# A change to a kernel

A Trainium2 kernel in Tile. Each change is traced through the code before it is run; then its result is given, and at the end why.

## The inputs

From the reference program:

~~~python
D_MODEL = 1024
BATCH = 1
SEQ = 1024
DEPTH = 2
GRID_W = 64
CTX_LEN = 256
EPS = 1e-6
NEG_INF = -1e30
N_MOD = 6
N_EVEN = (DEPTH + 1) // 2
N_ODD = DEPTH // 2
POOL_WINDOWS = (2, 4, 8, 16)
N_POOL_GROUPS = len(POOL_WINDOWS)
POOL_GROUP_DIM = D_MODEL // 8
POOL_WIDTH = N_POOL_GROUPS * POOL_GROUP_DIM
HEAD_DIM = 64
N_Q_HEADS = D_MODEL // 128
N_KV_HEADS = N_Q_HEADS // 4
GQA_GROUP = N_Q_HEADS // N_KV_HEADS
ATTN_WIDTH = N_Q_HEADS * HEAD_DIM
KV_WIDTH = N_KV_HEADS * HEAD_DIM
WINDOW = 128
ATTN_BLOCK = 128
ROPE_BASE = 10000.0
ROPE_FREQS = HEAD_DIM // 4
Q_END = POOL_WIDTH + ATTN_WIDTH
IN_EVEN = Q_END + 2 * KV_WIDTH
MIX_EVEN = POOL_WIDTH + ATTN_WIDTH
CHUNK = 128
N_SGU_GROUPS = 8
SGU_WIDTH = D_MODEL
SGU_GROUP_DIM = SGU_WIDTH // N_SGU_GROUPS
D_FF = 128 * ((8 * D_MODEL // 3 + 127) // 128)
CONV_W = 3
kernel_name = "hybrid_pool_swa_sgu_convffn_ctxprefix"
f32 = jnp.float32
_first_inputs = setup_inputs
_narrow_inputs = setup_inputs
~~~

The reference program's inputs, by name, type and shape:

~~~text
x: float32 [1, 1024, 1024]
c: float32 [1, 1024]
ctx: float32 [1, 256, 1024]
c_ctx: float32 [1024]
w_ada: float32 [2, 1024, 6144]
b_ada: float32 [2, 6144]
g_mix_pre: float32 [2, 1024]
g_mix_post: float32 [2, 1024]
g_ffn_pre: float32 [2, 1024]
g_ffn_post: float32 [2, 1024]
w_in_even: float32 [1, 1024, 1280]
w_pool: float32 [1, 4, 128, 128]
pool_scale: float32 [1, 512]
attn_sink: float32 [1, 8]
w_out_even: float32 [1, 1024, 1024]
w_in_odd: float32 [1, 1024, 2048]
sgu_ln_g: float32 [1, 1024]
sgu_ln_b: float32 [1, 1024]
sgu_w: float32 [1, 8, 128, 128]
sgu_b: float32 [1, 8, 128]
w_out_odd: float32 [1, 1024, 1024]
w_ffn_up: float32 [2, 1024, 5632]
ffn_conv_w: float32 [2, 3, 5632]
ffn_conv_b: float32 [2, 5632]
w_ffn_down: float32 [2, 2816, 1024]
~~~

## The kernel

This version passes the check below. Parts that the changes do not touch are left out, as marked.

~~~python
from contextlib import ExitStack, nullcontext
import numpy as np
import concourse.bass as bass
import concourse.tile as tile
from concourse import mybir
from concourse._compat import with_exitstack
F32 = mybir.dt.float32
F32R = mybir.dt.float32r
BF16 = mybir.dt.bfloat16
AF = mybir.ActivationFunctionType
ALU = mybir.AluOpType
AX = mybir.AxisListType
P = 128
D = 1024
T = 1024
C = 256
KC = 8
HT = 512
NF = 22
EPS = 1e-6
_COLS = {}
def _layout():
    at = 0
    for name, n in (("c", 8), ("cc", 8), ("b_ada", 96), ("g_mp", 16), ("g_fp", 16), ("ps", 4), ("ln_g", 8),
                    ("sink", 8), ("edge", 64)):
        _COLS[name] = at
        at += n
    return at
NCOL = _layout()
@with_exitstack
def hybrid_block(ctx: ExitStack, tc: tile.TileContext, x, cx, cols_d, rows_d, cvw_d, rope_d, ident_d, mask_d, wada_a,
                 wada_b, win_e, wpool, wout_e, win_u, win_v, wst, sgu_rows, lnb_rows, wout_o, wup, wdn, out):
    nc = tc.nc
    V, A, G = nc.vector, nc.scalar, nc.gpsimd
    def stt(out, in0, scalar, in1, op0, op1):
        V.scalar_tensor_tensor(out=out, in0=in0, scalar=scalar, in1=in1, op0=op0, op1=op1)
    def tt(out, in0, in1, op):
        V.tensor_tensor(out=out, in0=in0, in1=in1, op=op)
    const = ctx.enter_context(tc.tile_pool(name="const", bufs=1))
    big = ctx.enter_context(tc.tile_pool(name="big", bufs=6))
    xp = ctx.enter_context(tc.tile_pool(name="xp", bufs=2))
    np_ = ctx.enter_context(tc.tile_pool(name="np", bufs=4))
    sm = ctx.enter_context(tc.tile_pool(name="sm", bufs=4))
    dram = ctx.enter_context(tc.tile_pool(name="dram", bufs=1, space=bass.MemoryType.DRAM))
    pd = ctx.enter_context(tc.tile_pool(name="pd", bufs=3, space=bass.MemoryType.PSUM))
    pm = ctx.enter_context(tc.tile_pool(name="pm", bufs=1, space=bass.MemoryType.PSUM))
    wp = ctx.enter_context(tc.tile_pool(name="wp", bufs=3))
    def slot(shape, dtype, name):
        return big.tile(shape, dtype, tag="hh", name=name)
    def ntmp(name, dtype=F32):
        return np_.tile([P, HT + 16], dtype, tag="n", name=name)
    def xtmp(name):
        return xp.tile([P, D], F32, tag="x", name=name)
    def bank(name):
        return pd.tile([P, HT], F32, tag="pd", name=name)
    def mbank(name):
        return pm.tile([P, HT], F32, tag="pm", name=name)
    def up_banks(es, name):
        pool = es.enter_context(tc.tile_pool(name=name, bufs=4, space=bass.MemoryType.PSUM))
        return lambda name: pool.tile([P, HT], F32, tag="pu", name=name)
    def halves(hf):
        return slice(hf * HT, (hf + 1) * HT)
    cols = const.tile([P, NCOL], F32, name="cols")
    nc.sync.dma_start(out=cols, in_=cols_d)
    def col(name, i=0, n=1):
        return cols[:, _COLS[name] + i:_COLS[name] + i + n]
    ident = const.tile([P, P], F32, name="ident")
    nc.sync.dma_start(out=ident, in_=ident_d)
    ones_r = const.tile([P, P], F32R, name="ones_r")
# ... lines 70 to 72 left out
    ones = ones_r.bitcast(F32)
    epsc = const.tile([P, 1], F32, name="epsc")
    V.memset(epsc, EPS)
    junk = const.tile([P, D], BF16, name="junk")
    res = [x] + [dram.tile([8, P, D], F32, name=f"x{i}d") for i in (1, 2, 3)] + [out]
    silc = const.tile([P, 8, 2], F32, name="silc")
    A.activation(out=silc[:, :, 0], in_=col("c", 0, 8), func=AF.Silu)
    A.activation(out=silc[:, :, 1], in_=col("cc", 0, 8), func=AF.Silu)
    def raw_tile(name):
        return wp.tile([P, HT], F32, tag="raw", name=name, bufs=4)
    def piece(src, name, ahead=True):
        with tc.high_priority() if ahead else nullcontext():
            raw = raw_tile("raw" + name)
            nc.sync.dma_start(out=raw, in_=src)
            parts = wp.tile([P, 2, HT], F32R, tag="hl", name="hl" + name)
            hi, lo = parts[:, 0, :], parts[:, 1, :]
            A.copy(out=hi, in_=raw)
            tt(lo, raw, hi.bitcast(F32), ALU.subtract)
        return hi, lo
    def three(ps, a, b, first, last, more=False):
        nc.tensor.matmul(ps, a[0], b[0], start=first, stop=False, skip_group_check=more)
        nc.tensor.matmul(ps, a[0], b[1], start=False, stop=False, skip_group_check=more)
        nc.tensor.matmul(ps, a[1], b[0], start=False, stop=last, skip_group_check=more)
    def chunk_weights(src, name, ahead=True):
        return [piece(src[:, i * HT:(i + 1) * HT], f"{name}{i}", ahead) for i in range(2)]
    def wk(w, k):
        return tuple(t[:, (k % 4) * P:(k % 4 + 1) * P] for t in w[k // 4])
    def feature_proj(ps, w, xs):
        for k in range(KC):
            three(ps, wk(w, k), xs(k), k == 0, k == KC - 1)
    def token_proj(pu, xs, src, kn, blocks, evac, name, dhs=(0, 1)):
        for dh in dhs:
            banks = [pu(f"{name}{dh}{b}") for b in blocks]
            for k in range(kn):
                w = piece(src(k)[:, halves(dh)], f"{name}{dh}{k}")
                for ps, b in zip(banks, blocks):
                    three(ps, tuple(t[:, b * P:(b + 1) * P] for t in xs(k)), w, k == 0, k == kn - 1)
            for ps, b in zip(banks, blocks):
                evac(ps, b, dh)
    def rms(ss, n, name):
        r = sm.tile([P, 4], F32, tag="r", name="r" + name)[:, :n]
        q = sm.tile([P, 4], F32, tag="rq", name="rq" + name)[:, :n]
        A.activation(out=r, in_=ss, func=AF.Abs_reciprocal_sqrt, scale=1.0 / D, bias=epsc)
        stt(q, r, -0.5 / D, r, ALU.mult, ALU.mult)
        stt(q, ss, D * EPS, q, ALU.add, ALU.mult)
        stt(r, q, 1.5, r, ALU.add, ALU.mult)
        return r
    def square_sum(src, acc, n=D):
        A.activation(out=junk[:, :n], in_=src, func=AF.Square, accum_out=acc)
    def hslots(name):
        return slot([P, KC, HT], F32R, "hi" + name), slot([P, KC, HT], F32R, "lo" + name)
    ada = const.tile([P, 2, 48], F32, name="ada")
    adm = const.tile([P, 8, 2, 2], F32, name="adm")
    gms = const.tile([P, 8, 2], F32, name="gms")
    gmod = const.tile([P, 2, 2, 8], F32, name="gmod")
    def ada_first(b, raws, on_dve=(2, 3,)):
        def w(k):
            return raws[k // 2][:, (k % 2) * HT:(k % 2 + 1) * HT]
# ... lines 131 to 158 left out
        stt(gms[:, ds], adm[:, ds, 1, :], 1.0, col("g_mp", 2 * b, 2).unsqueeze(2).broadcast_to([P, 2, 2]), ALU.add,
            ALU.mult)
    def ada_sum(i, short=False):
        acc = ntmp(f"aacc{i}")[:, :HT]
        for q in range(4):
            if short:
                ws = [raw_tile(f"as{i}_{q}{kk}") for kk in range(2)]
                for kk in range(2):
                    nc.sync.dma_start(out=ws[kk], in_=wada_b[i, q][:, halves(kk)])
            else:
                raw = xtmp(f"ar{i}_{q}")
                nc.sync.dma_start(out=raw, in_=wada_b[i, q])
                ws = [raw[:, halves(kk)] for kk in range(2)]
            for kk in range(2):
                k = 2 * q + kk
                w = ws[kk]
                if k == 0:
                    V.tensor_scalar(out=acc, in0=w, scalar1=silc[:, k, 0:1], scalar2=None, op0=ALU.mult)
                else:
                    stt(acc, w, silc[:, k, 0:1], acc, ALU.mult, ALU.add)
        return acc
    grows = {}
    def ada_block(i):
        ada_finish(i, ada_sum(i))
    def ada_finish(i, acc):
        l, o = divmod(16 + 4 * i, 48)
        if o // 8 in (2, 5):
            parts = ntmp(f"ah{i}", F32R)[:, :HT], ntmp(f"al{i}", F32R)[:, :HT]
            A.copy(out=parts[0], in_=acc)
            tt(parts[1], acc, parts[0].bitcast(F32), ALU.subtract)
        ps = mbank(f"ab{i}")
        if o // 8 in (2, 5):
            m, hf = 2 * l + o // 24, (o % 8) // 4
            if hf == 0:
                grows[m] = const.tile([P, D], F32, tag="grow", name=f"grow{m}")
            for part in parts:
                nc.tensor.matmul(ps, ones_r, part, start=part is parts[0], stop=part is parts[1])
            b, g = ntmp(f"gb{i}")[:, :HT], ntmp(f"gg{i}")[:, :HT]
            nc.sync.dma_start(out=b, in_=rows_d[0, m:m + 1, halves(hf)].broadcast_to([P, HT]))
            nc.sync.dma_start(out=g, in_=rows_d[1, m:m + 1, halves(hf)].broadcast_to([P, HT]))
            tt(b, ps, b, ALU.add)
            tt(grows[m][:, halves(hf)], b, g, ALU.mult)
            return
        for j in range(4):
            nc.tensor.matmul(ps[:, j:j + 1], acc[:, j * P:(j + 1) * P], ones[:, 0:1], start=True, stop=True)
        tt(ada[:, l, o:o + 4], ps[:, 0:4], col("b_ada", 16 + 4 * i, 4), ALU.add)
        if o in (12, 36):
            w = o // 24
            stt(gmod[:, l, w, :], ada[:, l, 24 * w + 8:24 * w + 16], 1.0, col(("g_mp", "g_fp")[w], 8 * l, 8), ALU.add,
                ALU.mult)
    def modulated(ps, nk, n, k0, gs, sh, hi, lo, name, on_dve=False):
        full = ntmp("fu" + name)
        for i in range(nk):
            o, p = full[:, i * n:(i + 1) * n], ps[:, i * n:(i + 1) * n]
            if on_dve:
                V.tensor_scalar(out=o, in0=p, scalar1=gs(k0 + i), scalar2=sh(k0 + i), op0=ALU.mult, op1=ALU.add)
            else:
                A.activation(out=o, in_=p, func=AF.Identity, scale=gs(k0 + i), bias=sh(k0 + i))
        fv = full[:, :nk * n].rearrange("p (k t) -> p k t", k=nk)
        A.copy(out=hi, in_=fv)
        tt(lo, fv, hi.bitcast(F32), ALU.subtract)
    def post_pair(y, hf, pair, ss, step, h, nxt, name, to_h=True, on_dve=True, xins=None):
        s2 = sm.tile([P, 2], F32, tag="s2", name="s2" + name)
        tt(s2, ss[:, 4 * pair:4 * pair + 4:2], ss[:, 4 * pair + 1:4 * pair + 4:2], ALU.add)
        r = rms(s2, 2, "p" + name)
        sn = sm.tile([P, 2], F32, tag="sn", name="sn" + name)
        for i in range(2):
            b = 2 * pair + i
            if xins is None:
                xin = xtmp(f"xin{name}{i}")
                nc.sync.dma_start(out=xin, in_=res[step][4 * hf + b])
            else:
                xin = xins[i]
            yb = y[:, b, :]
            stt(yb, yb, r[:, i:i + 1], xin, ALU.mult, ALU.add)
            nc.sync.dma_start(out=res[step + 1][4 * hf + b], in_=yb)
            if nxt is not None:
                square_sum(yb, sn[:, i:i + 1])
        if nxt is None:
            return
        r = rms(sn, 2, "n" + name)
        for i in range(2):
            yb = y[:, 2 * pair + i, :]
            if on_dve:
                V.tensor_scalar(out=yb, in0=yb, scalar1=r[:, i:i + 1], scalar2=None, op0=ALU.mult)
            else:
                A.activation(out=yb, in_=yb, func=AF.Identity, scale=r[:, i:i + 1])
        if not to_h:
            return
        l, w = nxt
        for kp in range(4):
            ps = bank(f"tr{name}{kp}")
            for kk in range(2):
                for i in range(2):
                    k = 2 * kp + kk
                    nc.tensor.transpose(out=ps[:, (2 * kk + i) * P:(2 * kk + i + 1) * P],
                                        in_=y[:, 2 * pair + i, k * P:(k + 1) * P], identity=ident)
            tsl = slice(2 * pair * P, 2 * (pair + 1) * P)
# ... lines 257 to 259 left out
    def back_proj(pu, xs, src, kn, hf, step, name, blocks=(0, 1, 2, 3), y=None):
        y = slot([P, 4, D], F32, f"y{name}{hf}") if y is None else y
        ss = sm.tile([P, 8], F32, tag="ss", name=f"ss{name}{hf}{blocks[0]}")
        def evac(ps, b, dh):
            square_sum(ps, ss[:, 2 * b + dh:2 * b + dh + 1], HT)
            tt(y[:, b, halves(dh)], ps, grows[step][:, halves(dh)], ALU.mult)
        token_proj(pu, xs, src, kn, blocks, evac, f"{name}{hf}{blocks[0]}")
        return y, ss
    def post(ys, hf, step, nxt, name, on_dve=True):
        h = hslots("h" + name) if nxt is not None else None
        for pair in range(2):
            post_pair(ys[0], hf, pair, ys[1], step, h, nxt, f"{name}{pair}", on_dve=on_dve)
        return h
    def post_sums(ys, step, nxt, name, h0, b22, ts):
# ... lines 274 to 277 left out
        def split(t, kk, src):
            A.copy(out=t[:, 0, kk, :], in_=src)
            tt(t[:, 1, kk, :], src, t.bitcast(F32)[:, 0, kk, :], ALU.subtract)
        for pair in range(2):
            post_pair(y, 1, pair, ys[1], step, None, nxt, f"{name}{pair}", False)
        for kk in range(4):
            fs = []
            for q in range(2):
                k = kk + 4 * q
                ps = bank(f"tr{name}{k}")
                for i in range(4):
                    nc.tensor.transpose(out=ps[:, i * P:(i + 1) * P], in_=y[:, i, k * P:(k + 1) * P], identity=ident)
                fs.append(raw_tile(f"f{name}{k}"))
                A.activation(out=fs[q], in_=ps, func=AF.Identity, scale=gmod[:, l, w, k:k + 1],
                             bias=ada[:, l, 24 * w + k:24 * w + k + 1])
            b12, f22 = fs
            s1, s2, s4, s3 = (ntmp(f"t{i}{name}{kk}")[:, :HT] for i in (1, 2, 4, 3))
            tt(s1, b12, h0h[:, kk, :], ALU.subtract)
            tt(s1, s1, h0l[:, kk, :], ALU.subtract)
            tt(s2, f22, s1, ALU.subtract)
            split(t1, kk, s1)
            split(t2, kk, s2)
            tt(s4, h0h[:, kk + 4, :], s2, ALU.subtract)
            tt(s3, f22, b12, ALU.subtract)
            tt(s4, s4, h0l[:, kk + 4, :], ALU.add)
            split(t3, kk, s3)
            split(b22, kk, f22)
            split(t4, kk, s4)
    LEAD = 9
    def ffn(l, pu, h0, tail, step, nxt, background=()):
        order = [0, 1] + [f for j in range(NF) for f in (LEAD + j, 2 + j) if (f >= LEAD) == (f == LEAD + j) and f < NF]
        act_d = dram.tile([NF, P, T], F32, name=f"actd{l}")
        lead_d = dram.tile([LEAD, P, T], F32, name=f"leadd{l}")
        with ExitStack() as es:
            up = es.enter_context(tc.tile_pool(name=f"up{l}", bufs=1, reuse_waits="tile"))
            def up_slot(name):
                return up.tile([P, 2, 4, HT], F32R, tag="us", name=f"{name}_{l}", bufs=2)
            def op_slot(name):
                return slot([P, 2, 4, HT], F32R, f"{name}_{l}")
            ops = {}
            chain, c1s = {}, {}
            count = {"split": 0}
            def split(src, name):
                count["split"] += 1
                if count["split"] % 4:
                    t = wp.tile([P, 2, HT], F32R, tag="hl", name=name)
                else:
                    t = up.tile([P, 2, HT], F32R, tag="hx", name=name)
                A.copy(out=t[:, 0, :], in_=src)
                tt(t[:, 1, :], src, t.bitcast(F32)[:, 0, :], ALU.subtract)
                return t
            def product(ps, w, b, first):
                for k in range(4):
                    ks = slice(k * P, (k + 1) * P)
                    three(ps, (w[:, 0, ks], w[:, 1, ks]), b(k), first and k == 0, k == 3, not first)
            def raw_sum(f, name, in0, in1, op):
                s = raw_tile(f"{name}_{l}_{f}")
                tt(s, in0, in1, op)
                return s
            def c_tile(name):
                return up.tile([P, T], F32, tag="c", name=name, bufs=6)
            ring = {}
            def load(f):
                if "t" not in ring:
                    ring["t"], ring["n"] = slot([P, 4, T], F32, f"raw_{l}"), 0
                o = 2 * (ring["n"] % 2)
                ring["n"] += 1
                ring[f] = ring["t"][:, o, :], ring["t"][:, o + 1, :]
                with tc.high_priority():
                    for i in range(2):
                        nc.sync.dma_start(out=ring[f][i], in_=wup[l, f + i * NF])
            def stage_a(f):
                nm = f"{l}_{f}"
                ws = []
                if f >= LEAD:
                    load(f)
                for i in range(2):
                    with tc.high_priority():
                        if f >= LEAD:
                            raw = ring[f][0][:, halves(i)]
                        else:
                            raw = up.tile([P, HT], F32, tag="ra", name=f"ra{nm}_{i}", bufs=2)
                            nc.sync.dma_start(out=raw, in_=wup[l, f][:, halves(i)])
                        ws.append(split(raw, f"wa{nm}_{i}"))
                x = pu(f"x{nm}")
                c1 = c_tile(f"c1{nm}")
                product(x, ws[0], lambda k: (h0[0][:, k, :], h0[1][:, k, :]), True)
                A.copy(out=c1[:, 0:HT], in_=x)
                if f < LEAD:
                    product(x, ws[1], lambda k: (h0[0][:, 4 + k, :], h0[1][:, 4 + k, :]), False)
                    A.copy(out=c1[:, HT:T], in_=x)
                    nc.sync.dma_start(out=lead_d[f], in_=c1)
                    return
                chain[f], c1s[f] = x, c1
                y = bank(f"y{nm}")
                product(y, ws[1], lambda k: (h0[0][:, 4 + k, :], h0[1][:, 4 + k, :]), True)
                tt(c1[:, 0:HT], y, c1[:, 0:HT], ALU.add)
            def stage_b(f):
                nm = f"{l}_{f}"
                if f < LEAD:
                    load(f)
                    p1 = up.tile([P, HT], F32, tag="ra", name=f"p1{nm}", bufs=2)
                    nc.sync.dma_start(out=p1, in_=lead_d[f][:, 0:HT])
                    c1s[f] = c_tile(f"c1b{nm}")
                    nc.sync.dma_start(out=c1s[f][:, 0:HT], in_=lead_d[f][:, HT:T])
                    chain[f] = pu(f"xb{nm}")
                    A.copy(out=chain[f], in_=p1)
                g, u = ring[f]
                x, c1 = chain[f], c1s[f]
                with tc.high_priority():
                    a11, a12, a21, a22 = g[:, 0:HT], g[:, HT:T], u[:, 0:HT], u[:, HT:T]
                    s1 = raw_sum(f, "s1", a21, a22, ALU.add)
                    s2 = raw_sum(f, "s2", s1, a11, ALU.subtract)
# ... lines 391 to 393 left out
                    w3 = split(s3, f"w3{nm}")
                product(x, w2, ops["t2"], False)
                A.copy(out=c1[:, HT:T], in_=x)
                z = bank(f"z{nm}")
                product(z, w1, ops["t1"], True)
                c2 = c_tile(f"c2{nm}")
                A.copy(out=c2[:, HT:T], in_=z)
                product(x, w3, ops["t3"], False)
                tt(c2[:, HT:T], x, c2[:, HT:T], ALU.add)
                return f, z, c2, s2, a12, a22
            def conv(f, up_, c, name):
                fc = f + NF * up_
                w0, w1, w2, b = (cvw[:, t * 44 + fc:t * 44 + fc + 1] for t in range(4))
                a = c_tile(name)
                A.activation(out=a, in_=c, func=AF.Identity, scale=w1, bias=b)
                stt(a[:, 1:T], c[:, 0:T - 1], w0, a[:, 1:T], ALU.mult, ALU.add)
                stt(a[:, 0:T - 1], c[:, 1:T], w2, a[:, 0:T - 1], ALU.mult, ALU.add)
                return a
            def stage_c(f, z, c2, s2, a12, a22):
                nm = f"{l}_{f}"
                x, c1 = chain.pop(f), c1s.pop(f)
                with tc.high_priority():
                    s4 = raw_sum(f, "s4", a12, s2, ALU.subtract)
                    w4 = split(s4, f"w4{nm}")
                    w22 = split(a22, f"wd{nm}")
                product(z, w4, ops["b22"], False)
                tt(c1[:, HT:T], z, c1[:, HT:T], ALU.add)
                product(x, w22, ops["t4"], False)
                A.copy(out=c2[:, 0:HT], in_=x)
                g = conv(f, 0, c1, f"ag{nm}")
                A.activation(out=g, in_=g, func=AF.Silu)
                u = conv(f, 1, c2, f"au{nm}")
                tt(g, g, u, ALU.mult)
                nc.sync.dma_start(out=act_d[f], in_=g)
            b22 = up_slot("b22")
            ts = [op_slot("t1"), op_slot("t2"), op_slot("t3"), up_slot("t4")]
            cvw = up.tile([P, 176], F32, name="cvw")
            nc.sync.dma_start(out=cvw, in_=cvw_d[l])
            tail(b22, ts)
            for f in range(LEAD):
                stage_a(f)
            for n, t in zip(("b22", "t1", "t2", "t3", "t4"), [b22] + ts):
                ops[n] = lambda k, t=t: (t[:, 0, k, :], t[:, 1, k, :])
            background = list(background)
            late, pending = [], []
            for i, f in enumerate(order):
                late.append(stage_b(f))
                if i == 1:
                    stage_c(*late.pop(0))
                nf = order[i + 1] if i + 1 < NF else -1
                if nf >= LEAD:
                    stage_a(nf)
                if i > 0:
                    stage_c(*late.pop(0))
                if pending:
                    ada_finish(*pending.pop())
                elif f >= LEAD and background:
                    pending.append((background[0], ada_sum(background.pop(0))))
            assert not background and not pending
        nh = NF // 2
        es = ExitStack()
        yp = es.enter_context(tc.tile_pool(name=f"y{l}", bufs=2, side="right", reuse_waits="tile"))
        ys = [yp.tile([P, 4, D], F32, tag="y", name=f"yd{l}{hf}") for hf in range(2)]
        ss = [sm.tile([P, 8], F32, tag="ss", name=f"ssd{l}{hf}") for hf in range(2)]
        t2d = dram.tile([nh, P, HT], F32, name=f"t2d{l}")
        dn = ExitStack()
        dp = dn.enter_context(tc.tile_pool(name=f"dn{l}", bufs=3, reuse_waits="tile"))
        acts = {}
        def act(hf, j, k, load=False):
            i = 2 * k + j if hf else k + (1 - j) * nh
            if (hf, i // 8) not in acts:
                acts[hf, i // 8] = slot([P, 8, HT], F32, f"ac{l}_{hf}_{i // 8}")
            t = acts[hf, i // 8][:, i % 8, :]
            if load:
                nc.sync.dma_start(out=t, in_=act_d[order[j * nh + k]][:, halves(hf)])
            return t
        def wload(j, k, half, name):
            t = raw_tile(name)
            nc.sync.dma_start(out=t, in_=wdn[l, order[j * nh + k]][:, halves(half)])
            return t
        def combined(name, in0, in1, op):
            t = dp.tile([P, HT], F32, tag="sum", name=name, bufs=4)
            tt(t, in0, in1, op)
            return t
        def parts(src, pool, tag, name):
            t = pool.tile([P, 2, HT], F32R, tag=tag, name=f"{tag}{name}")
            A.copy(out=t[:, 0, :], in_=src)
            tt(t[:, 1, :], src, t.bitcast(F32)[:, 0, :], ALU.subtract)
            return t
        def step_of(banks, s_, t_, k, first, name):
            with tc.high_priority():
                sa, w = parts(s_, dp, "sa", name), parts(t_, wp, "hl", name)
            for b, ps in enumerate(banks):
                three(ps, tuple(sa[:, i, b * P:(b + 1) * P] for i in range(2)), (w[:, 0, :], w[:, 1, :]),
                      first and k == 0, k == nh - 1, not first)
            return sa
        def load_after(i, sa):
            t = act(1, i % 2, i // 2)
            A.copy(out=t[:, 0:1], in_=sa.bitcast(F32)[:, 0, 0:1])
            act(1, i % 2, i // 2, True)
        def s1_sums(upto):
            while len(summed) < upto:
                k = len(summed)
                tt(act(1, 0, k), act(1, 0, k), act(1, 1, k), ALU.add)
                summed.append(k)
        summed = []
        def y_at(hf, b, dh):
            return ys[hf][:, b, halves(dh)]
        def take(banks, hf, dh):
            with tc.high_priority():
                for b in range(4):
                    A.copy(out=y_at(hf, b, dh), in_=banks[b])
        def add(banks, hf, dh):
            with tc.high_priority():
                for b in range(4):
                    tt(y_at(hf, b, dh), banks[b], y_at(hf, b, dh), ALU.add)
            for b in range(4):
                square_sum(y_at(hf, b, dh), ss[hf][:, 2 * b + dh:2 * b + dh + 1], HT)
                tt(y_at(hf, b, dh), y_at(hf, b, dh), grows[step][:, halves(dh)], ALU.mult)
        def y_banks(name):
            return [mbank(f"{name}{l}0")] + [bank(f"{name}{l}{b}") for b in range(1, 4)]
        y = y_banks("p2")
        for k in range(nh):
            nm = f"d{l}_2_{k}"
            with tc.high_priority():
                a12, b21 = act(0, 1, k, True), wload(1, k, 0, "b21" + nm)
            load_after(k, step_of(y, a12, b21, k, True, nm))
        take(y, 0, 0)
        x_ = [pu(f"px{l}{b}") for b in range(4)]
        for k in range(nh):
            nm = f"d{l}_1_{k}"
            with tc.high_priority():
                a11, b11 = act(0, 0, k, True), wload(0, k, 0, "b11" + nm)
            load_after(nh + k, step_of(x_, a11, b11, k, True, nm))
            with tc.high_priority():
                s1_sums((nh + k - 2) // 2)
        add(x_, 0, 0)
        y = y_banks("p5")
        for k in range(nh):
            nm = f"d{l}_5_{k}"
            with tc.high_priority():
                s1_sums(k + 1)
                s1 = act(1, 0, k)
                row = xtmp("b1" + nm)
                nc.sync.dma_start(out=row, in_=wdn[l, order[k]])
                b11, b12 = row[:, 0:HT], row[:, HT:D]
                t1 = combined("t1" + nm, b12, b11, ALU.subtract)
            step_of(y, s1, t1, k, True, nm)
            with tc.high_priority():
                tt(s1, s1, act(0, 0, k), ALU.subtract)
                b22 = wload(1, k, 1, "b22" + nm)
                t2 = combined("t2" + nm, b22, t1, ALU.subtract)
                nc.sync.dma_start(out=t2d[k], in_=t2)
            step_of(x_, s1, t2, k, False, nm + "b")
        take(y, 1, 1)
        take(x_, 0, 1)
        for k in range(nh):
            nm = f"d{l}_3_{k}"
            with tc.high_priority():
                b22 = wload(1, k, 1, "b22" + nm)
                s4 = combined("s4" + nm, act(0, 1, k), act(1, 0, k), ALU.subtract)
            step_of(y, s4, b22, k, False, nm)
        add(y, 0, 1)
        for k in range(nh):
            nm = f"d{l}_7_{k}"
            with tc.high_priority():
                b22, b12 = wload(1, k, 1, "b22" + nm), wload(0, k, 1, "b12" + nm)
                t3 = combined("t3" + nm, b22, b12, ALU.subtract)
                s3 = combined("s3" + nm, act(1, 1, k), act(1, 0, k), ALU.subtract)
            step_of(x_, s3, t3, k, False, nm)
        add(x_, 1, 1)
        h0 = post((ys[0], ss[0]), 0, step, nxt, f"f{l}0", False)
        def t4_of(k, nm):
            with tc.high_priority():
                b21, t2 = wload(1, k, 0, "b21" + nm), raw_tile("t2r" + nm)
                nc.sync.dma_start(out=t2, in_=t2d[k])
                return combined("t4" + nm, b21, t2, ALU.subtract)
        def last(blocks):
            for b in blocks:
                square_sum(x_[b], ss[1][:, 2 * b:2 * b + 1], HT)
                tt(y_at(1, b, 0), x_[b], grows[step][:, 0:HT], ALU.mult)
        if nxt is not None:
            for k in range(nh):
                nm = f"d{l}_4_{k}"
                step_of(x_, act(1, 1, k), t4_of(k, nm), k, False, nm)
            last(range(4))
            dn.close()
            return h0, (ys[1], ss[1]), es
        xins = [dp.tile([P, D], F32, tag="xl", name=f"xl{i}", bufs=2) for i in range(2)]
        for i in range(2):
            nc.sync.dma_start(out=xins[i], in_=res[step][6 + i])
        kept = [slot([P, 4, 2, HT], F32R, f"t4_{l}_{i}") for i in range(3)]
        for pair in range(2):
            bs = (2 * pair, 2 * pair + 1)
            tsl = slice(2 * pair * P, 2 * (pair + 1) * P)
            for k in range(nh):
                nm = f"d{l}_4_{k}{pair}"
                w = kept[k // 4][:, k % 4]
                with tc.high_priority():
                    if pair == 0:
                        t4 = t4_of(k, nm)
                        A.copy(out=w[:, 0, :], in_=t4)
                        tt(w[:, 1, :], t4, w.bitcast(F32)[:, 0, :], ALU.subtract)
                    a22 = act(1, 1, k)[:, tsl]
                    sa = dp.tile([P, 2, HT], F32R, tag="sa", name="sa" + nm)[:, :, 0:2 * P]
                    A.copy(out=sa[:, 0, :], in_=a22)
                    tt(sa[:, 1, :], a22, sa.bitcast(F32)[:, 0, :], ALU.subtract)
                for i, b in enumerate(bs):
                    three(x_[b], tuple(sa[:, j, i * P:(i + 1) * P] for j in range(2)), (w[:, 0, :], w[:, 1, :]),
                          False, k == nh - 1, True)
            last(bs)
            post_pair(ys[1], 1, pair, ss[1], step, None, None, f"f{l}1{pair}", xins=xins if pair else None)
        dn.close()
        es.close()
    with ExitStack() as es:
        ea = ExitStack()
        at = ea.enter_context(tc.tile_pool(name="attn", bufs=1))
        def tile4(tag, dtype, name):
            return at.tile([P, T], dtype, tag=tag, name=name, bufs={"q": 8, "k": 4}[tag])
        araws = {}
        def ada_load(b):
            araws[b] = []
            for q in range(4):
                j = (4 * b + q) % 5
                raw = tile4("q" if j < 2 else "k", F32, f"aw{b}{q}")
                nc.sync.dma_start(out=raw, in_=wada_a[b, q])
                araws[b].append(raw)
# ... lines 621 to 624 left out
        s0 = sm.tile([P, 10], F32, name="s0", bufs=1)
        def normed(tiles, i0, name):
            n = len(tiles)
            for i, t in enumerate(tiles):
                square_sum(t, s0[:, i0 + i:i0 + i + 1])
            r = rms(s0[:, i0:i0 + n], n, name)
            for i, t in enumerate(tiles):
                V.tensor_scalar(out=t, in0=t, scalar1=r[:, i:i + 1], scalar2=None, op0=ALU.mult)
        def x_load(hf):
            for b in range(4):
                nc.sync.dma_start(out=xs[hf][:, b, :], in_=x[4 * hf + b])
# ... lines 636 to 642 left out
        nsink = at.tile([P, 8], F32, name="nsink")
        V.tensor_scalar(out=nsink, in0=col("sink", 0, 8), scalar1=-1.0, scalar2=None, op0=ALU.mult)
        def keys(src, n, dh, dl):
            for i in range(2):
                s = src[64 * i:64 * i + 64, :n]
                A.copy(out=dh[i][64 * i:64 * i + 64], in_=s)
                A.copy(out=dh[i][64 - 64 * i:128 - 64 * i], in_=s)
                tt(dl[i][64 * i:64 * i + 64], s, dh[i].bitcast(F32)[64 * i:64 * i + 64], ALU.subtract)
                A.copy(out=dl[i][64 - 64 * i:128 - 64 * i], in_=zeros[64 - 64 * i:128 - 64 * i, :n])
        psq = ea.enter_context(tc.tile_pool(name="psq", bufs=2, space=bass.MemoryType.PSUM))
        def two_banks(name):
            return psq.tile([P, T], F32, tag="s", name=name)
        def both(name):
            ps = two_banks(name)
            return [ps[:, halves(hf)] for hf in range(2)]
# ... lines 658 to 660 left out
        def latent(k, hf):
            ps = bank(f"xt{k}{hf}")
            for b in range(4):
                nc.tensor.transpose(out=ps[:, b * P:(b + 1) * P], in_=xs[hf][:, b, k * P:(k + 1) * P], identity=ident)
            modulated(ps, 1, HT, k, lambda k: gms[:, k, 0:1], lambda k: adm[:, k, 0, 0:1], h[hf][0][:, k:k + 1, :],
                      h[hf][1][:, k:k + 1, :], f"x{k}{hf}")
            for i in range(2):
                w = tuple(t[:, (k % 4) * P:(k % 4 + 1) * P] for t in wkv[i])
                three(ps_kv[i][hf], w, (h[hf][0][:, k, :], h[hf][1][:, k, :]), k == 0, k == KC - 1)
        def context(k):
            ps = bank(f"xt{k}c")
            for b in range(2):
                nc.tensor.transpose(out=ps[:, b * P:(b + 1) * P], in_=ctxs[b][:, k * P:(k + 1) * P], identity=ident)
            modulated(ps, 1, C, k, lambda k: gms[:, k, 1:2], lambda k: adm[:, k, 0, 1:2],
                      hc[0][k // 4][:, k % 4:k % 4 + 1, :], hc[1][k // 4][:, k % 4:k % 4 + 1, :], f"x{k}c")
# ... lines 676 to 698 left out
        kch = [at.tile([P, C], F32R, name=f"kch{i}") for i in range(2)]
        kcl = [at.tile([P, C], F32R, name=f"kcl{i}") for i in range(2)]
        vv = at.tile([P, 10, P], F32, name="vv")
        def in_proj(c, name, single=False):
            w = chunk_weights(win_e[c], name)
            ps = [bank(f"p{name}{hf}") for hf in range(2)] if single else both(f"p{name}")
            for hf in range(2):
                feature_proj(ps[hf], w, lambda k: (h[hf][0][:, k, :], h[hf][1][:, k, :]))
            return ps
        def views(ts_, sl):
            return [t[:, sl] for t in ts_]
        with tc.tile_pool(name="rope", bufs=1) as rp:
            rope = rp.tile([P, 2, T], F32, name="rope")
            nc.sync.dma_start(out=rope, in_=rope_d.rearrange("p (a t) -> p a t", a=2))
            swap = [(j + 16) % 32 for j in range(32)]
            def rotated(ps, hf, name):
                sl = halves(hf)
                raw = ntmp("rr" + name)[:, :HT]
                A.copy(out=raw, in_=ps)
                sh = ntmp("rs" + name)[:, :HT]
                V.stream_shuffle(sh, raw, mask=swap)
                tt(raw, raw, rope[:, 0, sl], ALU.mult)
                tt(sh, sh, rope[:, 1, sl], ALU.mult)
                tt(raw, raw, sh, ALU.add)
                return raw
# ... lines 724 to 740 left out
            def q_proj(j):
                ps = in_proj(4 + j, f"q{j}")
                for hf in range(2):
                    raw = rotated(ps[hf], hf, f"q{j}{hf}")
                    sl = halves(hf)
                    for i in range(2):
                        a, b = slice(64 * i, 64 * i + 64), slice(64 - 64 * i, 128 - 64 * i)
                        t = qs[j + 4 * i]
                        A.copy(out=t[a, sl], in_=raw[a])
                        tt(t[b, sl], raw[a], t.bitcast(F32)[a, sl], ALU.subtract)
            def u_proj(g, single=False):
# ... lines 752 to 755 left out
                kept = sm.tile([P, 8], F32, tag="kept", name=f"kept{g}", bufs=2)
# ... lines 757 to 792 left out
        pq = ea.enter_context(tc.tile_pool(name="pq", bufs=3))
        pbuf2 = pq.tile([P, 2, 640], F32, name="pbuf2", bufs=1)
        mask = pq.tile([P, 3, P], BF16, name="mask", bufs=1)
# ... lines 796 to 798 left out
        def pool_unit(g, hf, w):
            s = us[:, g, halves(hf)]
            ph = ntmp(f"ph{g}{hf}", F32R)
            pl = ntmp(f"pl{g}{hf}", F32R)
            A.copy(out=ph[:, :HT], in_=s)
            tt(pl[:, :HT], s, ph.bitcast(F32)[:, :HT], ALU.subtract)
            ps = mbank(f"pp{g}{hf}")
            three(ps, tuple(t[:, g * P:(g + 1) * P] for t in w), (ph[:, :HT], pl[:, :HT]), True, True)
            mh, ml = mixs[hf]
            A.activation(out=mh[:, g, :], in_=ps, func=AF.Identity, scale=col("ps", g))
            stt(ml[:, g, :], ps, col("ps", g), mh.bitcast(F32)[:, g, :], ALU.mult, ALU.subtract)
        identb = mask[:, 2, :]
        stat = {"i": 0}
        def scores(n, kv):
# ... lines 813 to 817 left out
            sums = sm.tile([P, 4], F32, tag="sums", name=f"su{n}{kv}")
            negm = sm.tile([P, 4], F32, tag="negm", name=f"ng{n}{kv}")
            es_ = sm.tile([P, 4], F32, tag="esk", name=f"es{n}{kv}")
            pr = []
            a = slice(64 * kv, 64 * kv + 64)
            for j in range(4):
# ... lines 824 to 835 left out
                mx = sm.tile([P, 1], F32, tag="mx", name=f"mx{n}{kv}{j}")
# ... lines 837 to 841 left out
                A.activation(out=pt, in_=ps[:, off:HT + C], func=AF.Exp, scale=0.125, bias=negm[:, j:j + 1],
                             accum_out=sums[:, j:j + 1])
                pr.append(pt)
            tt(es_, negm, nsink[:, 4 * kv:4 * kv + 4], ALU.subtract)
            A.activation(out=es_, in_=es_, func=AF.Exp)
            tt(sums, sums, es_, ALU.add)
            V.reciprocal(sums, sums)
            for j in range(4):
                if j % 2:
                    A.activation(out=pr[j], in_=pr[j], func=AF.Identity, scale=sums[:, j:j + 1])
                else:
                    V.tensor_scalar(out=pr[j], in0=pr[j], scalar1=sums[:, j:j + 1], scalar2=None, op0=ALU.mult)
            return n, kv, nb, lo, a, pr
        def attend(n, kv, nb, lo, a, pr):
            po = (bank if n < 4 else mbank)(f"o{n}{kv}")[0:64, :]
            nch = nb + 2
            both_pt = None
            for c in range(nch):
                tr = bank(f"tr{n}{kv}{c}")
                for j in range(4):
                    nc.tensor.transpose(out=tr[:, j * P:(j + 1) * P], in_=pr[j][:, c * P:(c + 1) * P], identity=ident)
                if c % 2 == 0:
                    both_pt = xtmp(f"pt{n}{kv}{c}")
                pt = both_pt[:, halves(c % 2)]
                if c % 2:
                    V.tensor_copy(pt, tr)
                else:
                    A.copy(out=pt, in_=tr)
                kb = lo + c if c < nb else 8 + c - nb
                nc.tensor.matmul(po, vv[:, kb, a], pt, start=c == 0, stop=c == nch - 1)
            mh, ml = mixs[n // 4]
            tsl = slice((n % 4) * P, (n % 4 + 1) * P)
# ... lines 874 to 876 left out
        units = [scores(0, 0)]
        u_proj(2, True)
        units.append(scores(0, 1))
        u_proj(1, True)
        u_proj(0, True)
        mixs += [hslots(f"x{hf}") for hf in range(2)]
        wpl = piece(wpool, "pool")
        order = [(n, kv) for n in range(8) for kv in range(2)]
        late = {5: 4, 10: 5}
        for i, (n, kv) in enumerate(order):
            if i >= len(units):
                units.append(scores(n, kv))
            if i:
                attend(*units[i - 1])
            if i < 8:
                pool_unit(3 - i // 2, i % 2, wpl)
            if i in late:
                acc = ada_sum(late[i], True)
            if i - 2 in late:
                ada_finish(late[i - 2], acc)
        attend(*units[-1])
        ea.close()
        pu = up_banks(ctx, "pub")
        def mix(hf):
            return lambda k: (mixs[hf][0][:, k, :], mixs[hf][1][:, k, :])
# ... lines 902 to 907 left out
    with ExitStack() as es:
        cs = es.enter_context(tc.tile_pool(name="cs", bufs=1, reuse_waits="tile"))
        bias = cs.tile([P, 8, P], F32, name="sbias")
        ws = cs.tile([P, D], F32, name="ws")
        nc.sync.dma_start(out=ws, in_=wst)
        vs = [slot([P, 4, D], F32, "vs0")]
        h = [h0]
        def v_proj(hf, dhs=(0, 1)):
            def evac(ps, b, dh):
                A.activation(out=vs[hf][:, b, halves(dh)], in_=ps, func=AF.Gelu_apprx_tanh)
            token_proj(pu, lambda k: (h[hf][0][:, k, :], h[hf][1][:, k, :]), lambda k: win_v[k], KC, (0, 1, 2, 3), evac,
                       f"sv{hf}", dhs)
        def v_norm(hf):
            agg = sm.tile([P, 4, 2], F32, tag="agg", name=f"agg{hf}", bufs=2)
            for n in range(4):
                st = sm.tile([P, 2, 6], F32, tag="bst", name=f"bst{hf}{n}", bufs=2)
                for i in range(2):
                    V.bn_stats(out=st[:, i, :], in_=vs[hf][:, n, i * HT:(i + 1) * HT])
                V.bn_aggr(out=agg[:, n, :], in_=st)
            rs = sm.tile([P, 4], F32, tag="rs", name=f"rs{hf}", bufs=2)
            A.activation(out=rs, in_=agg[:, :, 1], func=AF.Sqrt, bias=epsc)
            V.reciprocal(rs, rs)
            for n in range(4):
                V.tensor_scalar(out=vs[hf][:, n, :], in0=vs[hf][:, n, :], scalar1=agg[:, n, 0:1],
                                scalar2=rs[:, n:n + 1], op0=ALU.subtract, op1=ALU.mult)
        v_proj(0, (0,))
        h.append(post(ys, 1, 1, (1, 0), "f01"))
        ye.close()
        vs.append(slot([P, 4, D], F32, "vs1"))
        v_proj(0, (1,))
        for i in range(2):
            hs_ = halves(i)
            rows, lnb = ntmp(f"rows{i}")[0:2, :HT], ntmp(f"lnb{i}")[0:2, :HT]
            nc.sync.dma_start(out=rows, in_=sgu_rows[:, hs_])
            nc.sync.dma_start(out=lnb, in_=lnb_rows[:, hs_])
            ps = mbank(f"rw{i}")
            nc.tensor.matmul(ps[0:1, :], ones[:, 0:1], ws[:, hs_], start=True, stop=True)
            A.copy(out=rows[0:1, :], in_=ps[0:1, :])
            ps = mbank(f"sb{i}")
            for g in range(4):
                gs = slice(g * P, (g + 1) * P)
                nc.tensor.matmul(ps[:, gs], lnb[:, gs], rows[:, gs], start=True, stop=True)
            A.copy(out=bias[:, 4 * i:4 * i + 4, :], in_=ps.rearrange("p (g q) -> p g q", g=4))
        v_proj(1)
        v_norm(0)
        v_norm(1)
        mp = es.enter_context(tc.tile_pool(name="mp", bufs=1, reuse_waits="tile"))
        ms = []
        accs = []
        for g in range(8):
            w = chunk_weights(win_u[g], f"su{g}")
            m = mp.tile([P, 2, T], F32R, name=f"m{g}") if g < 7 else slot([P, 2, T], F32R, "m7")
            for hf in range(2):
                sl = halves(hf)
                ps = pu(f"psu{g}{hf}")
                feature_proj(ps, w, lambda k: (h[hf][0][:, k, :], h[hf][1][:, k, :]))
                pt = bank(f"st{g}{hf}")
                for n in range(4):
                    nc.tensor.matmul(pt[:, n * P:(n + 1) * P], vs[hf][:, n, g * P:(g + 1) * P],
                                     ws[:, g * P:(g + 1) * P], start=True, stop=True)
                t = ntmp(f"tt{g}{hf}")[:, :HT]
                stt(t.rearrange("p (n q) -> p n q", n=4), pt.rearrange("p (n q) -> p n q", n=4), col("ln_g", g),
                    bias[:, g:g + 1, :].broadcast_to([P, 4, P]), ALU.mult, ALU.add)
                ge = ntmp(f"gu{g}{hf}")[:, :HT]
                A.activation(out=ge, in_=ps, func=AF.Gelu_apprx_tanh)
                tt(t, t, ge, ALU.mult)
                A.copy(out=m[:, 0, sl], in_=t)
                tt(m[:, 1, sl], t, m.bitcast(F32)[:, 0, sl], ALU.subtract)
            ms.append(m)
            if accs:
                ada_finish(*accs.pop())
            if g < 6:
                accs.append((12 + g, ada_sum(12 + g)))
        def mix1(hf):
            return lambda k: (ms[k][:, 0, halves(hf)], ms[k][:, 1, halves(hf)])
        ys = back_proj(pu, mix1(0), lambda k: wout_o[k], KC, 0, 2, "o")
        h0 = post(ys, 0, 2, (1, 1), "b0")
        ys = back_proj(pu, mix1(1), lambda k: wout_o[k], KC, 1, 2, "o")
    ffn(1, pu, h0, lambda b22, ts: post_sums(ys, 2, (1, 1), "b1", h0, b22, ts), 3, None, range(18, 20))
def _constants():
    rows = T // 64
    row = np.repeat(np.arange(rows), 64).astype(np.float32)
    colp = np.tile(np.arange(64), rows).astype(np.float32)
    inv = (np.float32(10000.0) ** (-np.arange(16, dtype=np.float32) / np.float32(16))).astype(np.float32)
    ang = np.stack([row[None, :] * inv[:, None], colp[None, :] * inv[:, None]], 0).astype(np.float32)
    cos, sin = np.cos(ang).astype(np.float32), np.sin(ang).astype(np.float32)
    r = np.arange(P) % 64
    axis, half, f = r // 32, (r % 32) // 16, r % 16
    ct = cos[axis, f]
    st = np.where(half[:, None] == 0, -sin[axis, f], sin[axis, f])
    rope = np.concatenate([ct, st], 1).astype(np.float32)
    ident = np.eye(P, dtype=np.float32)
    i, j = np.arange(P)[:, None], np.arange(P)[None, :]
    big = np.float32(-8e30)
    mask = np.concatenate([np.where(j >= i, 0, big), np.where(j <= i, 0, big), np.eye(P)], 1).astype(np.float32)
    edge = np.ones((4, 2, 8), np.float32)
    for g in range(4):
        w, hw = 2 << g, 1 << g
# ... lines 1006 to 1009 left out
def _pack(w, n):
    k = w.shape[0] // P
    return np.ascontiguousarray(w.reshape(k, P, n, P).transpose(2, 1, 0, 3)).reshape(n, P, k * P)
def _col(v):
    return np.ascontiguousarray(v.reshape(-1, P).T)
def kernel(**inputs):
# ... lines 1016 to 1034 left out
    ins = {
# ... lines 1036 to 1051 left out
        "sgu_rows": np.concatenate([np.zeros((1, D), np.float32), a["sgu_b"][0].reshape(1, D)], 0),
        "lnb_rows": np.concatenate([a["sgu_ln_b"][0].reshape(1, D), np.ones((1, D), np.float32)], 0),
        "wout_o": a["w_out_odd"][0].reshape(KC, P, D),
        "wup": np.stack([_pack(a["w_ffn_up"][l], 44) for l in range(2)]),
        "wdn": a["w_ffn_down"].reshape(2, NF, P, D),
    }
    nc = _bacc.Bacc("TRN2", target_bir_lowering=False, num_devices=1)
    arrays, args = {}, []
    for name, v in ins.items():
        v = np.ascontiguousarray(v)
        arrays[f"in_{name}_dram"] = v
        args.append(nc.dram_tensor(f"in_{name}_dram", v.shape, mybir.dt.from_np(v.dtype), kind="ExternalInput").ap())
    args.append(nc.dram_tensor("out_0_dram", (8, P, D), F32, kind="ExternalOutput").ap())
    with tile.TileContext(nc) as tc:
        hybrid_block(tc, *args)
    r = _run(nc, [arrays], core_ids=[0])
    return r.results[0]["out_0_dram"].reshape(1, T, D)
~~~

## The check

Each version is built for the chip and then run in the instruction-level simulator with its race detector on. The run must end, and the outputs must be finite and agree with the reference within bounds. A version can fail by a data race, a semaphore race, a deadlock, NaN or inf, wrong values, a read of memory that it has not written, or a refusal by the build. The simulator fills memory that was never written with NaN and refuses most reads of bytes that still belong to an earlier tile. Tile gives a tile its slot at its first write; tiles of one tag take their slots in the order in which the code first writes them, while other ready work may be reordered; a deadlock over slots is found when the kernel is built. The race detector takes semaphore waits and drains, with what follows from them, as order. Queue order serves between TensorE's matmuls and transposes, except in the row-tile case below; on another engine it does not order a compute instruction's write after an earlier compute instruction's read, whatever the distance. It also counts as data races, when nothing orders them, two engines on one PSUM bank and 32-partition quadrant, reads included; two matmuls from different row tiles of one tiling mode into one bank and quadrant; and two Pool instructions in which different Q7 cores both read or both write the same 16 partitions, the cores being counted from each operand's start partition. A wait on an engine's compute instruction covers its earlier compute instructions. Most reads of SBUF or PSUM bytes last written under another tensor's name are refused, padding included.

## Change 1, to the kernel above

~~~diff
--- before.py
+++ after.py
@@ -308,6 +308,17 @@
         order = [0, 1] + [f for j in range(NF) for f in (LEAD + j, 2 + j) if (f >= LEAD) == (f == LEAD + j) and f < NF]
         act_d = dram.tile([NF, P, T], F32, name=f"actd{l}")
         lead_d = dram.tile([LEAD, P, T], F32, name=f"leadd{l}")
+        early = []
+        nh = NF // 2
+        acts = {}
+        def act(hf, j, k, load=False):
+            i = 2 * k + j if hf else k + (1 - j) * nh
+            if (hf, i // 8) not in acts:
+                acts[hf, i // 8] = slot([P, 8, HT], F32, f"ac{l}_{hf}_{i // 8}")
+            t = acts[hf, i // 8][:, i % 8, :]
+            if load:
+                nc.sync.dma_start(out=t, in_=act_d[order[j * nh + k]][:, halves(hf)])
+            return t
         with ExitStack() as es:
             up = es.enter_context(tc.tile_pool(name=f"up{l}", bufs=1, reuse_waits="tile"))
             def up_slot(name):
@@ -425,6 +436,18 @@
                 u = conv(f, 1, c2, f"au{nm}")
                 tt(g, g, u, ALU.mult)
                 nc.sync.dma_start(out=act_d[f], in_=g)
+            def first_operands():
+                with tc.high_priority():
+                    for k in range(2):
+                        a12 = act(0, 1, k, True)
+                        if k == 0:
+                            t = [up.tile([P, HT], F32R, tag="ra", name=f"sf{l}{i}", bufs=2) for i in range(2)]
+                        else:
+                            c = up.tile([P, 2, HT], F32R, tag="c", name=f"sc{l}", bufs=6)
+                            t = [c[:, i, :] for i in range(2)]
+                        A.copy(out=t[0], in_=a12)
+                        tt(t[1], a12, t[0].bitcast(F32), ALU.subtract)
+                        early.append(t)
             b22 = up_slot("b22")
             ts = [op_slot("t1"), op_slot("t2"), op_slot("t3"), up_slot("t4")]
             cvw = up.tile([P, 176], F32, name="cvw")
@@ -443,6 +466,8 @@
                 nf = order[i + 1] if i + 1 < NF else -1
                 if nf >= LEAD:
                     stage_a(nf)
+                if i == NF - 1:
+                    first_operands()
                 if i > 0:
                     stage_c(*late.pop(0))
                 if pending:
@@ -450,7 +475,6 @@
                 elif f >= LEAD and background:
                     pending.append((background[0], ada_sum(background.pop(0))))
             assert not background and not pending
-        nh = NF // 2
         es = ExitStack()
         yp = es.enter_context(tc.tile_pool(name=f"y{l}", bufs=2, side="right", reuse_waits="tile"))
         ys = [yp.tile([P, 4, D], F32, tag="y", name=f"yd{l}{hf}") for hf in range(2)]
@@ -458,15 +482,6 @@
         t2d = dram.tile([nh, P, HT], F32, name=f"t2d{l}")
         dn = ExitStack()
         dp = dn.enter_context(tc.tile_pool(name=f"dn{l}", bufs=3, reuse_waits="tile"))
-        acts = {}
-        def act(hf, j, k, load=False):
-            i = 2 * k + j if hf else k + (1 - j) * nh
-            if (hf, i // 8) not in acts:
-                acts[hf, i // 8] = slot([P, 8, HT], F32, f"ac{l}_{hf}_{i // 8}")
-            t = acts[hf, i // 8][:, i % 8, :]
-            if load:
-                nc.sync.dma_start(out=t, in_=act_d[order[j * nh + k]][:, halves(hf)])
-            return t
         def wload(j, k, half, name):
             t = raw_tile(name)
             nc.sync.dma_start(out=t, in_=wdn[l, order[j * nh + k]][:, halves(half)])
@@ -480,16 +495,19 @@
             A.copy(out=t[:, 0, :], in_=src)
             tt(t[:, 1, :], src, t.bitcast(F32)[:, 0, :], ALU.subtract)
             return t
-        def step_of(banks, s_, t_, k, first, name):
+        def step_of(banks, s_, t_, k, first, name, sa=None):
             with tc.high_priority():
-                sa, w = parts(s_, dp, "sa", name), parts(t_, wp, "hl", name)
+                if sa is None:
+                    both = parts(s_, dp, "sa", name)
+                    sa = [both[:, i, :] for i in range(2)]
+                w = parts(t_, wp, "hl", name)
             for b, ps in enumerate(banks):
-                three(ps, tuple(sa[:, i, b * P:(b + 1) * P] for i in range(2)), (w[:, 0, :], w[:, 1, :]),
+                three(ps, tuple(sa[i][:, b * P:(b + 1) * P] for i in range(2)), (w[:, 0, :], w[:, 1, :]),
                       first and k == 0, k == nh - 1, not first)
             return sa
         def load_after(i, sa):
             t = act(1, i % 2, i // 2)
-            A.copy(out=t[:, 0:1], in_=sa.bitcast(F32)[:, 0, 0:1])
+            A.copy(out=t[:, 0:1], in_=sa[0].bitcast(F32)[:, 0:1])
             act(1, i % 2, i // 2, True)
         def s1_sums(upto):
             while len(summed) < upto:
@@ -516,8 +534,9 @@
         for k in range(nh):
             nm = f"d{l}_2_{k}"
             with tc.high_priority():
-                a12, b21 = act(0, 1, k, True), wload(1, k, 0, "b21" + nm)
-            load_after(k, step_of(y, a12, b21, k, True, nm))
+                sa = early[k] if k < len(early) else None
+                a12, b21 = act(0, 1, k, sa is None), wload(1, k, 0, "b21" + nm)
+            load_after(k, step_of(y, a12, b21, k, True, nm, sa))
         take(y, 0, 0)
         x_ = [pu(f"px{l}{b}") for b in range(4)]
         for k in range(nh):
@@ -935,13 +954,16 @@
         ye.close()
         vs.append(slot([P, 4, D], F32, "vs1"))
         v_proj(0, (1,))
+        unit = cs.tile([P, 1], F32, name="unit")
+        A.copy(out=unit, in_=vs[0][:, 3, HT:HT + 1])
+        A.copy(out=unit, in_=ones[:, 0:1])
         for i in range(2):
             hs_ = halves(i)
             rows, lnb = ntmp(f"rows{i}")[0:2, :HT], ntmp(f"lnb{i}")[0:2, :HT]
             nc.sync.dma_start(out=rows, in_=sgu_rows[:, hs_])
             nc.sync.dma_start(out=lnb, in_=lnb_rows[:, hs_])
             ps = mbank(f"rw{i}")
-            nc.tensor.matmul(ps[0:1, :], ones[:, 0:1], ws[:, hs_], start=True, stop=True)
+            nc.tensor.matmul(ps[0:1, :], unit, ws[:, hs_], start=True, stop=True)
             A.copy(out=rows[0:1, :], in_=ps[0:1, :])
             ps = mbank(f"sb{i}")
             for g in range(4):
@@ -974,10 +996,10 @@
                 A.copy(out=m[:, 0, sl], in_=t)
                 tt(m[:, 1, sl], t, m.bitcast(F32)[:, 0, sl], ALU.subtract)
             ms.append(m)
-            if accs:
-                ada_finish(*accs.pop())
             if g < 6:
                 accs.append((12 + g, ada_sum(12 + g)))
+            if g > 1:
+                ada_finish(*accs.pop(0))
         def mix1(hf):
             return lambda k: (ms[k][:, 0, halves(hf)], ms[k][:, 1, halves(hf)])
         ys = back_proj(pu, mix1(0), lambda k: wout_o[k], KC, 0, 2, "o")
~~~

### Trace

1. The hunks in order.
   - Hunk 1: `nh`, `acts` and `act` move to the top of `ffn`, and `early` is new there. `act` takes `big` slots (tag "hh", bufs 6).
   - Hunk 2: `first_operands` loads two act slices, then splits them into two "ra" tiles (bufs 2) and one "c" tile (bufs 6) of pool `up`.
   - Hunk 3: it is called at `i == NF - 1`, before the last `stage_c`.
   - Hunks 4 and 5: the old definitions go.
   - Hunk 6: `step_of` takes an optional `sa`, now a pair; `load_after` reads `sa[0]`.
   - Hunk 7: step d_2 uses `early[k]` for k = 0, 1 and skips those loads.
   - Hunk 8: a `[P, 1]` tile `unit` in `cs` replaces `ones[:, 0:1]` as stationary operand of the "rw" matmuls.
   - Hunk 9: in the g loop `ada_sum` now precedes `ada_finish`, which starts at g = 2 and takes `accs.pop(0)`. This touches tag "n" of `np_`, bufs 4.

2. Does the early load read `act_d` before it is written? `act(0, 1, k, True)` reads `act_d[order[11 + k]]`, that is `order[11]` and `order[12]`. The order runs 0, 1, 9, 2, 10, 3, 11, 4, 12, 5, 13, 6, 14, 7, 15, 8, 16 to 21, so these are f = 6 and f = 14. At i = 0, stage_b(0) alone runs. At i = 1 both stage_c(0) and stage_c(1) run, and from i = 2 each trip ends with its own stage_c. At i = 21 the stores of trips 11 and 12 are long issued, and Tile's dependency tracking makes the loads wait for them.

3. Does `ac_0_0` find a "hh" slot? Held there are h0 hi, h0 lo, t1, t2, t3 and the ring tile: 6 of 6. The last reader of h0 is `stage_a(order[21])`, at i = 20, earlier in the code. Its two slots come free without anything from the new block, and `ac_0_0` takes one. The later first writes are `ac_1_0`, `ac_0_1` and so on, in the former order. No cycle here.

4. Do "ra" and "c" have room? The "ra" users are `stage_a` and `stage_b` with f < 9. The last such f is 8, at i = 15, so both slots are free at i = 21. For "c", the last trip holds c1, c2, ag and au; with `sc` that is 5 of 6. A `[P, 2, HT]` F32R tile is 4096 bytes a partition, the same as `[P, T]` F32. Both fit.

5. Are the operands and views of the pair legal? For k = 0, `t[0]` is a tile; for k = 1 it is the slice `c[:, 0, :]`. Both forms are bitcast elsewhere (`ph.bitcast(F32)`, `hi.bitcast(F32)`). `sa[i][:, b * P:(b + 1) * P]` covers 512 columns for b = 0 to 3. With `sa` absent, `both` yields the same two slices as before. In `load_after` the copy writes `t[:, 0:1]` from `sa[0]`, and the DMA then overwrites it; both writes are to one tracked tile. This closes.

6. Are `early` tiles read after their pool has closed? `up` is left before step d_2, whose matmuls and `load_after` read them. Releases depend on all accessors of a tile, so a `dn` or `yd` tile over those bytes would wait for the d_2 matmuls of k = 0 and 1. Those need only `wp` and `big` tiles and PSUM banks, none of which waits on `dn`. The first `dn` write is `sa` of k = 2, after them in the code. Whether the builder objects to a late access is not shown by the printed lines. The question stays open as a possible refusal, and the verdict does not rest on it.

7. Is `unit` defined when read? The first `A.copy` writes it from `vs[0][:, 3, HT:HT + 1]`, which `v_proj(0, (1,))` has written. The second overwrites it with `ones[:, 0:1]`. Both are on ScalarE, and Tile orders the two writes and the matmul's read after them. The matmul contracts fp32 `[P, 1]` with fp32 `ws`, giving the former value in one row. The values are unchanged.

8. Does the new order in the g loop fit tag "n"? `ada_sum` writes `acc = ntmp(...)`, so each pending sum holds one of the 4 "n" slots until `ada_finish` has read it.
   - g = 0: t and ge for each hf, then acc12. Pending: [12].
   - g = 1: t and ge again, while acc12 holds one slot; then acc13. Pending: [12, 13], and `g > 1` is false.
   - g = 2: t and ge use the two remaining slots and free them after the split into `m`. Then `ada_sum(14)` writes acc14, and `ada_finish(12, acc12)` follows. Three slots are held on entry to it: acc12, acc13, acc14.

9. What does `ada_finish(12, ...)` take? `divmod(16 + 48, 48)` gives l = 1, o = 16, and `o // 8` is 2, so the gate branch runs. `A.copy(out=parts[0], in_=acc)` gives ah12 its slot: 4 of 4. Next, `tt(parts[1], acc, parts[0].bitcast(F32), ALU.subtract)` is the first write of al12, a fifth "n" tile.

10. Can any of the four be released first?
    - acc12 is read by this very `tt`.
    - ah12 is read by it too, and by the `ones_r` matmul.
    - acc13 is read by `ada_finish(13)`, at g = 3. That is also a gate block (o = 20, `o // 8` = 2), and its ah13 is a later "n" tile.
    - acc14 is read only by `ada_finish(14)`, at g = 4, whose matmuls write ab14, a later tile of tag "pm" (bufs=1) than ab12, and ab12 cannot be finished without al12.

    Could the scheduler place al12 ahead of acc14? Tiles of one tag are first written in code order: acc12, acc13, acc14, ah12, al12. Could acc13's finish run early? It needs ah13, which comes after al12. No slot can come free, so al12 waits for ever.

11. Does the earlier form confirm the count? There the finish came before the next sum with one acc pending. The peak was acc, ah, al, then gb and gg once acc was released: 4 of 4. The new order adds two pending sums. `ntmp` has one tag, "n", in `np_` with bufs=4, and no line raises it. The conflict stands.

12. Weighing: the index moves, the early load and `unit` close. The late read of `up` tiles is unsettled. The slot cycle at g = 2 is certain on every schedule and is found while the kernel is built. The forecast is that the build stops with a deadlock over the "n" slots, at the first write of `al12`.

Verdict before the run: it deadlocks (chance of passing: 4 in 100).

### Result

The version deadlocked.

~~~text
DeadlockException: Deadlock detected!
Tile al12_10559 (needed by I-10561, InstTensorTensor from kernel.py::38) is waiting for a slot of tag 'n' of pool 'np' (bufs=4); all of that tag's slots are held by aacc12_10337, aacc13_10439, aacc14_10541, ah12_10558.
Tile ar15_2_10666 (needed by I-10667, InstDMACopy from kernel.py::170) is waiting for a slot of tag 'x' of pool 'xp' (bufs=2); all of that tag's slots are held by ar15_0_10658, ar15_1_10662.
Tile st41_10760 (needed by I-10761, InstMatmult from kernel.py::988) is waiting for a slot of tag 'pd' of pool 'pd' (bufs=3); all of that tag's slots are held by st30_10608, st31_10645, st40_10723.
Tile psu50_10806 (needed by I-10807, InstMatmult from kernel.py::93) is waiting for a slot of tag 'pu' of pool 'pub' (bufs=4); all of that tag's slots are held by psu30_10583, psu31_10620, psu40_10698, psu41_10735.
Tile hlsu61_10910 (needed by I-10911, InstTensorCopy from kernel.py::89) is waiting for a slot of tag 'hl' of pool 'wp' (bufs=3); all of that tag's slots are held by hlsu50_10797, hlsu51_10802, hlsu60_10905.
Tile rawo0001_11109 (needed by I-11110, InstDMACopy from kernel.py::86) is waiting for a slot of tag 'raw' of pool 'wp' (bufs=4); all of that tag's slots are held by rawo0000_11092, rawsu61_10908, rawsu70_10994, rawsu71_10999.
If the tiles on a line above must be live at the same time, raise bufs= for their tag or give some of them another tag.
  line 1087, in kernel: with tile.TileContext(nc) as tc:
~~~

## Trying a fix

Steps 8 to 10 found this: the first line of the message has al12 waiting in tag 'n' of pool 'np' (bufs=4), held by aacc12, aacc13, aacc14 and ah12. One repair is to keep the third sum from being written before block 12 is finished, while the two-group deferral stays.

~~~diff
--- before.py
+++ after.py
@@ -997,8 +997,8 @@
                 tt(m[:, 1, sl], t, m.bitcast(F32)[:, 0, sl], ALU.subtract)
             ms.append(m)
+            if g > 1:
+                ada_finish(*accs.pop(0))
             if g < 6:
                 accs.append((12 + g, ada_sum(12 + g)))
-            if g > 1:
-                ada_finish(*accs.pop(0))
         def mix1(hf):
             return lambda k: (ms[k][:, 0, halves(hf)], ms[k][:, 1, halves(hf)])
~~~

At g = 2 only acc12 and acc13 are held, so ah12 and al12 make four. gb12 can take the slot of acc12, and gg12 that of ah12 after its matmul. The t and ge tiles keep two slots while two sums wait. All six blocks finish by g = 7. The message arose at the exit of TileContext, so tracing accepted the late reads of the early tiles; their lifetime after the pool closes remains the main risk. Chance of passing: 80 in 100.

The patched version passed the check.

The run confirms that the build orders all instructions and the outputs stay within bounds; the patched version was not run on a chip. The patch cures the fault for the check. It keeps finishes from g = 2 with `pop(0)`, and gives up only the placing of `ada_sum` ahead of `ada_finish` within a trip. The late reads of the `early` tiles passed too, in the one run that tested every hunk together. Keeping the third sum behind block 12's finish is one repair, not the only one that could be tried: the message also names a larger `bufs`. A fifth "n" slot would hold al12 beside the four tiles listed, but whether SBUF has room for it was not tried.

## Why change 1 failed

The rule that decides the case comes from the check's text: tiles of one tag are first written in code order. A sum that stands ahead of a finish in the code therefore claims its slot before the finish's temporaries, and no reordering of ready work can help. Before the change, `ada_finish(*accs.pop())` stood ahead of the append, so each finish began with only its own sum pending.

On a chip. The build stops while the instructions are being ordered, so no program exists and nothing reaches a chip.

The trace in hindsight. Steps 8 to 10 decided it, and the counts they rest on hold. Step 6 left open whether the builder objects to reading `early` tiles after pool `up` is left. The patched version keeps those lines and passed, so that doubt is settled for the check, as are the early load and `unit`. No second fault was shown. The run also shows that two pending sums on entry to a gate block's finish fit in four slots: the third sum was one too many, and the two-group deferral itself was not at fault.

To carry over. When a loop's finish call is deferred or moved behind the next sum, count the pending tiles of the shared tag on entry to the finish, then add the tiles it writes before its first release, and compare with bufs.
